# A change to a kernel

A Trainium2 kernel in raw Bass. Each change is traced through the code before it is run; then its result is given, and at the end why.

## The inputs

From the reference program:

~~~python
D_MODEL = 1024
BATCH = 1
SEQ = 512
DEPTH = 2
GRID_W = 64
CTX_LEN = 256
N_MIXERS = 2
GLA_HEADS = 4
GLA_DK = D_MODEL // 2
GLA_DV = D_MODEL
GLA_DK_HEAD = GLA_DK // GLA_HEADS
GLA_DV_HEAD = GLA_DV // GLA_HEADS
GLA_LOW_RANK = 16
GLA_GATE_NORM = 16.0
GLA_CHUNK = 64
ROPE_BASE = 10000.0
NA_HEADS = 16
NA_HEAD_DIM = D_MODEL // NA_HEADS
NA_KH = 8
NA_KW = 16
D_FF = 2816
CONV_W = 3
EPS = 1e-6
MLA_HEADS = 8
QK_NOPE_DIM = 64
QK_ROPE_DIM = 32
QK_HEAD_DIM = QK_NOPE_DIM + QK_ROPE_DIM
V_HEAD_DIM = 64
Q_LORA_RANK = 384
KV_LORA_RANK = 256
ROPE_THETA = 10000.0
Q_BLOCK = 128
RWKV_HEAD_DIM = 64
RWKV_HEADS = 4
RWKV_WIDTH = RWKV_HEADS * RWKV_HEAD_DIM
DECAY_LORA = 64
AAA_LORA = 64
GATE_LORA = 128
MV_LORA = 32
GN_EPS = 64e-5
CONV_WIDTH = 256
CONV_K = 3
D_FF_2 = 4 * D_MODEL
N_BRANCH = 3
NORM_EPS = 1e-6
GATE_COLS = N_BRANCH * D_MODEL
MLA_COLS = Q_LORA_RANK + KV_LORA_RANK + QK_ROPE_DIM
RWKV_COLS = 3 * RWKV_WIDTH + DECAY_LORA + AAA_LORA + GATE_LORA
def setup_inputs(seed=0):
    out = dict(first_inputs(seed))
    for name, value in second_inputs(seed + 1).items():
        if name != "x":
            out[name + "_2"] = value
    return out
def setup_inputs(seed=0):
    import zlib
    import numpy as np
    out = dict(_drawn_inputs(seed))
    spreads = {}
    factors = {'norm1_g': 4.235,
     'norm2_g': 4.04,
     'ffn_conv_b': 6.329,
     'gla_a_b': 3.822,
     'gla_norm_g': 7.955,
     'na_rpb': 8.0,
     'mla_q_a_norm_2': 8.0,
     'mla_kv_a_norm_2': 6.423,
     'mla_q_norm_2': 8.0,
     'mla_k_norm_2': 8.0,
     'rwkv_w2_2': 5.763,
     'rwkv_a0_2': 4.202,
     'rwkv_k_k_2': 2.858,
     'rwkv_k_a_2': 2.706,
     'rwkv_ln_w_2': 3.156,
     'rwkv_ln_b_2': 8.0,
     'rwkv_v_mu_2': 3.514,
     'rwkv_v0_2': 7.405}
    for name, (base, spread) in spreads.items():
        noise = np.random.default_rng([zlib.crc32(name.encode()), seed]).standard_normal(out[name].shape)
        drawn = base * np.exp(spread * noise) if base else spread * noise
        out[name] = __import__('jax').numpy.asarray(drawn.astype(out[name].dtype))
    for name, factor in factors.items():
        out[name] = (out[name] * factor).astype(out[name].dtype)
    return out
~~~

## The kernel

This version passes the check below. Parts that the changes do not touch are left out, as marked.

~~~python
import numpy as np
import concourse.bass as bass
import concourse.mybir as mybir
F32 = mybir.dt.float32
I32 = mybir.dt.int32
FR = mybir.dt.float32r
ALU = mybir.AluOpType
ACT = mybir.ActivationFunctionType
AX = mybir.AxisListType
D = 1024
TL, TC = 512, 256
TA = TL + TC
# ... lines 13 to 27 left out
    at, out = 0, {}
# ... lines 29 to 36 left out
    at, out = 0, {}
# ... lines 38 to 50 left out
        self.sem, self.count, self.end, self.slot, self.bank, self.maker = {}, {}, {}, {}, {}, {}
    def at(self, *key):
        if not key or key[0] is None:
            return None, 0
        if not self.sem:
            return None, 0
        return self.sem[key[0]], self.count[key]
# ... lines 58 to 63 left out
    def then_inc(self, sem, by):
        return self
class Port:
    def __init__(self, name, eng, ev):
        self.name, self.eng, self.ev = name, eng, ev
        self.n, self.seen, self.own = {}, {}, None
    def up(self, name, *key):
        by = 16 if self.name == "sp" else 1
        assert self.ev.maker.setdefault(name, self.name) == self.name, name
        n = self.n[name] = self.n.get(name, 0) + by
        if key or name not in self.ev.count:
            if self.ev.sem:
                assert n <= self.ev.count[(name,) + key], (name, key)
            else:
                self.ev.count[(name,) + key] = n
        if self.name != "sp":
            self.own = (name, n)
        return self.ev.sem.get(name), by
    def wait_ge(self, sem, n):
        if sem is None or n <= self.seen.get(sem.name, 0):
            return
        self.seen[sem.name] = n
        if self.eng is not None:
            self.eng.wait_ge(sem, n)
    def end(self, stage):
        self.ev.end[stage, self.name] = self.own
# ... lines 90 to 96 left out
    def mm(self, o, l, r, start, stop):
        return self.eng.matmul(o, lhsT=l, rhs=r, start=start, stop=stop) if self.eng else Nothing()
    def tr(self, o, i, idn):
        return self.eng.transpose(o, i, idn) if self.eng else Nothing()
    def dma(self, dst, src):
        return self.eng.dma_start(dst, src) if self.eng else Nothing()
    def f(self, o, i, func, bias=0.0, scale=1.0, total=None):
        self.behind()
        return self.eng.activation(o, i, func, bias=bias, scale=scale, accum_out=total) if self.eng else Nothing()
    def tt(self, o, a, b, op):
        self.behind()
        return self.eng.tensor_tensor(o, a, b, op) if self.eng else Nothing()
# ... lines 109 to 113 left out
    def stt(self, o, a, s, b, op0, op1):
        self.behind()
        return self.eng.scalar_tensor_tensor(out=o, in0=a, scalar=s, in1=b, op0=op0, op1=op1) if self.eng else Nothing()
# ... lines 117 to 144 left out
def run(gen):
    for _ in gen:
        pass
class Banks:
    def __init__(self, ev, PS, ids, size, freed):
        self.ev, self.PS, self.ids, self.size, self.freed, self.i = ev, PS, ids, size, freed, 0
# ... lines 151 to 153 left out
        self.ev.bank[key] = (b, self.size)
        before = []
# ... lines 156 to 160 left out
def program(nc, T, out, ctx):
    ev = Events()
    at = ev.at
    VS, NV = vec_spec()
    CS, NC = const_spec()
    NSLOT, SLOT = 3, 2048
# ... lines 167 to 181 left out
    ringr = nc.alloc_sbuf_tensor_at("ring_r", [128, NSLOT * SLOT], FR, offset=ring_at)
    Xr = nc.alloc_sbuf_tensor_at("Xt_r", [128, 8 * TA], FR, offset=x_at)[:, :].rearrange("p (k t) -> p k t", k=8)
    Ar = nc.alloc_sbuf_tensor_at("arow_r", [128, 512], FR, offset=arow_at)
    NBr = nc.alloc_sbuf_tensor_at("NBt_r", [128, 2 * TA], FR, offset=nb_at)
    Ht = ctx.enter_context(nc.sbuf_tensor("Ht", [128, 8 * TA], F32))
    scr = ctx.enter_context(nc.sbuf_tensor("scr", [128, SCR], F32))
    def one_pass(name, o, n):
        return nc.alloc_sbuf_tensor_at(name, [128, n], FR, offset=at_ + 4 * o)
    FF = [one_pass("ffn_h", 0, 16 * TA), one_pass("ffn_g", 16 * TA, 16 * TA), one_pass("ffn_w", 32 * TA, 4 * 2048)]
    GF = [one_pass(n, 8 * TA + o, m) for n, o, m in (("mrg_m", 16 * TL, 8 * TL), ("mrg_n", 8 * TL, 8 * TL))]
# ... lines 192 to 197 stand in the diff
    H = Ht[:, :].rearrange("p (k t) -> p k t", k=8)
# ... lines 199 to 203 left out
    XL = X[:, :, TC:TA]
    H2 = one_pass("h2_h", 4 * TL, 8 * TL)[:, :].rearrange("p (k t) -> p k t", k=8)
# ... lines 206 to 210 left out
        o, _ = VS[name]
# ... lines 212 to 226 left out
    def stream(sp, key, freed, parts):
        i = turn["slot"] % NSLOT
        turn["slot"] += 1
        before = turn["used"].get(i)
        turn["used"][i] = freed
        ev.slot[key] = i
        o = i * SLOT
        if before:
            sp.wait_ge(*at(*before))
        for W, k0, nk, c0, cw in parts:
            v = ring[:, o:o + nk * cw].rearrange("p (k c) -> p k c", k=nk)
            src = W[k0 * 128:(k0 + nk) * 128, c0:c0 + cw].rearrange("(k p) c -> p k c", p=128)
            sp.dma(v, src).then_inc(*sp.up(f"w{i}_in", *key))
            o += nk * cw
        assert o <= (i + 1) * SLOT
    def loaded(*key):
        return at(f"w{ev.slot.get(key, 0)}_in", *key)
    def slot(key, *parts):
        o, got = ev.slot.get(key, 0) * SLOT, []
        for nk, cw in parts:
            got.append(ring[:, o:o + nk * cw].rearrange("p (k c) -> p k c", k=nk))
            o += nk * cw
        return got
# ... lines 250 to 255 left out
    class Split:
# ... lines 257 to 259 left out
        def view(self, j, part):
            W, k0, nk, c0, cw = self.specs[j]
# ... lines 262 to 267 left out
        def act(self, act, upto):
            for j in range(self.made["act"], min(upto, len(self.specs))):
                W, k0, nk, c0, cw = self.specs[j]
# ... lines 271 to 275 left out
        def dve(self, dve, upto):
            for j in range(self.made["dve"], min(upto, len(self.specs))):
                W, k0, nk, c0, cw = self.specs[j]
# ... lines 279 to 282 left out
    def products(pe, ring_, split, j, nk, segs, src, ready, full, freed, half=None):
        wh, wl = split.tiles(j)
# ... lines 285 to 292 left out
        for k in range(nk):
            if half and 2 * k == nk:
                half()
            for t in range(nt):
                c = slice(128 * t, 128 * t + 128)
                for s, (t0, tn) in enumerate(segs):
                    hi, lo = src(k, t0, tn)
# ... lines 300 to 309 left out
        t0, tn = seg
# ... lines 311 to 315 left out
        t0, tn = seg
# ... lines 317 to 329 left out
        for s, (t0, tn) in enumerate(segs):
# ... lines 331 to 336 left out
        for s, (t0, tn) in enumerate(segs):
# ... lines 338 to 355 left out
    def rstd_of(st, s, tn):
        return psum("nx", st, 7, s)[:, 0:tn]
    def norm_dve(dve, st, segs, gain, shift, lo):
        late, z = [], 0
        def low():
            k, s, y = late.pop(0)
            hi_, lo_ = lo(k, *segs[s])
            y = like(y, lo_)
            hi_ = hi_ if len(hi_.shape) == len(lo_.shape) else like(hi_, lo_)
            dve.wait_ge(*at("nh", st, k, s))
            if shift is not None:
                dve.stt(lo_, y, shift(k, s), hi_.bitcast(F32), ALU.add, ALU.subtract).then_inc(*dve.up("nl", st, k, s))
            else:
                dve.tt(lo_, y, hi_.bitcast(F32), ALU.subtract).then_inc(*dve.up("nl", st, k, s))
        for k in range(8):
            for s, (t0, tn) in enumerate(segs):
                dve.wait_ge(*at("rs_full", st, s, "row"))
                y = sqt[z % 2][:, 0:tn]
                z += 1
                dve.stt(y, X[:, k, t0:t0 + tn], gain(k, s), rstd_of(st, s, tn), ALU.mult,
                        ALU.mult).then_inc(*dve.up("nx", st, k, s))
                if late:
                    low()
                late.append((k, s, y))
        while late:
            low()
    def norm_act(act, st, segs, shift, hi):
        z = 0
        for k in range(8):
            for s, (t0, tn) in enumerate(segs):
                act.wait_ge(*at("nx", st, k, s))
                o, y = hi(k, t0, tn)[0], sqt[z % 2][:, 0:tn]
                y = like(y, o)
                z += 1
                if shift is not None:
                    act.f(o, y, ACT.Identity, bias=shift(k, s)).then_inc(*act.up("nh", st, k, s))
                else:
                    act.f(o, y, ACT.Copy).then_inc(*act.up("nh", st, k, s))
    def ada_gain(i, half, col):
        return (lambda k, s: GN[2 * i + half][:, k, col[s]:col[s] + 1],
                lambda k, s: MOD[i][:, 24 * half + k, col[s]:col[s] + 1])
    def ada_sp(sp, i, g0, g1):
        for g in range(g0, g1):
            for half in range(2):
                stream(sp, ("ada", i, g, half), ("ada_pe", "ada_full", i, g, half), [(T["ada_w"][i], 4 * half, 4, g * 512, 512)])
            for _ in range(6):
                yield
    def ada_pe(pe, rg, i, g0, g1):
        for g in range(g0, g1):
            o, before = rg.take("ada_row", i, g)
            emptied(pe, before)
            pe.wait_ge(*at("silu", 1))
            for half in range(2):
                v, = slot(("ada", i, g, half), (4, 512))
                pe.wait_ge(*loaded("ada", i, g, half))
                for k in range(4):
                    t = pe.mm(o[32 * k:32 * k + 32, :], scw[:, 4 * half + k, :], v[:, k, :], half == 0, half == 1)
                t.then_inc(*pe.up("ada_pe", "ada_full", i, g, half))
                yield
            yield
            yield
            o, before = rg.take("ada_mod", i, g)
            emptied(pe, before)
            pe.wait_ge(*at("ada_row", i, g))
            pe.wait_ge(*at("ld_sel"))
            for j in range(4):
                t = pe.mm(o[:, 2 * j:2 * j + 2], arow_[:, 128 * j:128 * j + 128], sel4, True, True)
            t.then_inc(*pe.up("ada_pe", "ada_tr", i, g))
            yield
            yield
    def ada_act(act, i, g0, g1):
        for g in range(g0, g1):
            yield
            yield
            yield
            act.wait_ge(*at("ada_pe", "ada_full", i, g, 1))
            if i + g:
                act.wait_ge(*at("ada_pe", "ada_tr", i - (g < 1), (g - 1) % 12))
            act.f(arow_[:, :], psum("ada_row", i, g), ACT.Copy).then_inc(*act.up("ada_row", i, g))
            yield
            yield
            yield
    def ada_dve(dve, i, g0, g1):
        for g in range(g0, g1):
            yield
            yield
            yield
            yield
            yield
            dve.wait_ge(*at("ada_pe", "ada_tr", i, g))
            dve.wait_ge(*at("ld_sv"))
            dve.tt(MOD[i][:, 4 * g:4 * g + 4, :], psum("ada_mod", i, g)[:, 0:8].rearrange("p (n s) -> p n s", s=2),
                   bc(V(f"ada_b{i}", 4 * g, 4), 2, 2), ALU.add).then_inc(*dve.up("ada_mod", i, g))
            for half, nm in ((0, "norm1_g"), (1, "norm2_g")):
                if g == 6 * half + 3:
                    dve.stt(GN[2 * i + half], MOD[i][:, 24 * half + 8:24 * half + 16, :], 1.0,
                            bc(V(f"{nm}{i}", 0, 8), 2, 2), ALU.add, ALU.mult).then_inc(*dve.up("gn", i, half))
            yield
    ga = Arena()
    O = ga(8 * TA).rearrange("p (k t) -> p k t", k=8)
    slotm, blockm = ga(352), ga(128)
    cosg, sing = ga(TL), ga(TL)
    permg = ga(128)
    g_w2 = ga(1024)
    T1 = NBt[:, 2 * TA:3 * TA]
    QK = [ga(2 * TA).rearrange("p (w t) -> p w t", w=2) for _ in range(2)]
    VB = [ga(6 * 256).rearrange("p (c e) -> p c e", c=6) for _ in range(2)]
    LZ = ga(2 * TA)
    B2 = [ga(2 * TA).rearrange("p (d t) -> p d t", d=2) for _ in range(2)]
    QE = [[ga(TA), ga(TA)], [ga(TA)]]
# ... lines 466 to 474 stand in the diff
    rtmp = ga(TL)
    hq = [NBt[:, e * TA:e * TA + TA] for e in range(2)]
    hd_ = NBt[:, 0:TA]
    scw = ga(256).rearrange("p (k s) -> p k s", k=8)
# ... lines 479 to 488 stand in the diff
    f_steps = [(h, c) for h in range(HG) for c in range(5)]
# ... lines 490 to 500 left out
    def gla_turns(levels, chunks, bg, seen):
# ... lines 502 to 504 left out
        def ready(k):
            while k < len(g_items) and g_items[k][0] not in seen["have"]:
                pump(1)
        for _ in levels(0):
            pump(1)
        for k in range(len(g_items)):
            ready(k + 1)
            e = levels(k + 1) if k + 1 < len(g_items) else iter(())
            for _ in chunks(k):
                next(e, None)
                pump(4)
            if k % 3 == 2:
                seen["fin"].add(g_items[k][0])
            for _ in e:
                pump(4)
        run(bg)
    def both(*gens):
        live = list(gens)
        while live:
# ... lines 524 to 530 stand in the diff
                    yield
                yield from inputs(*a)
                yield from both(project(*a), gates(*a))
                yield from ready(*a)
            elif what == "back":
                yield from back(*a)
                seen["have"].add(a[0])
            elif what == "finish":
# ... lines 539 to 600 stand in the diff
                            yield
                    yield
                o, before = cur["rg"].take("roped", "rope_u", h, q)
                emptied(pe, before)
                pe.wait_ge(*at("gla_made", "g_in", h, q, 1))
                pe.wait_ge(*at("ld_perm_g"))
                pe.mm(o, permg, QK[h % 2][:, q, TC:TA], True, True).then_inc(*pe.up("gla_in_full", "rope_full", h, q))
# ... lines 608 to 620 stand in the diff
        def inputs(h):
            pe.wait_ge(*at("ld_gw2"))
            pe.wait_ge(*at("t1", 1))
            for d in range(2):
                for s, (t0, tn) in enumerate(LC):
                    o, before = cur["rg"].take("z_in", h, d, s)
                    emptied(pe, before)
                    pe.mm(o[:, 0:tn], g_w2[0:32, d * 512 + h * 128:d * 512 + h * 128 + 128], T1[0:32, t0:t0 + tn], True,
                          True).then_inc(*pe.up("decay_full", "z_full", h, d, s))
                yield
            yield
        def gates(h):
            for _ in range(17):
                yield
        def ready(h):
            yield
            yield
        def back(h):
            for n, c in enumerate(back_order):
# ... lines 640 to 646 left out
                if n < 5:
# ... lines 648 to 650 left out
                    pe.wait_ge(*at("gla_made", "g_v", h, 5))
# ... lines 652 to 663 left out
        def levels(k):
            h, seg = g_items[k]
            z = h % 2
            outs = []
            for l in range(LEV + 2):
# ... lines 669 to 681 left out
                if l >= 2:
# ... lines 683 to 686 left out
                    for x, o in enumerate(outs):
                        a = 128 * x
                        if j < 2:
                            hs = SUBS[j]
                            for b in range(0, 128, 2 * hs):
                                lo, hi = slice(b, b + hs), slice(b + hs, b + 2 * hs)
# ... lines 693 to 703 left out
        def chunks(k):
# ... lines 705 to 738 left out
            values(1)
# ... lines 740 to 753 stand in the diff
                yield
                if n == 0:
                    o, before = cur["rg"].take("gla_normed", "fn_v", h)
# ... lines 757 to 762 left out
                    t.then_inc(*pe.up("gla_in_full", "fn_full", h))
                yield
                yield
            for s, (t0, tn) in enumerate(LC):
                o, before = cur["rg"].take("gla_normed", "fn_o", h, s)
                emptied(pe, before)
                pe.wait_ge(*at("gla_normed", "fn_d", h))
                pe.mm(o[:, 0:tn], ones, hd_[:, t0:t0 + tn], True, True).then_inc(*pe.up("gla_in_full", "fn_row", h, s))
                yield
# ... lines 772 to 778 stand in the diff
        act.wait_ge(*at("ld_x"))
        for n in range(8):
            for s, seg in enumerate(LC):
                if n >= 2:
                    act.wait_ge(*at("ss_v" if s == 0 else "ss_p", "g", n - 1, s))
                square_act(act, "g", n, s, seg, s)
# ... lines 785 to 799 stand in the diff
                    if h >= 2:
                        act.wait_ge(*at("o_full", h - 2, 0, 5))
# ... lines 802 to 807 stand in the diff
            for c in range(6):
                yield
                act.wait_ge(*at("gla_in_full", "gv_full", h, c))
# ... lines 811 to 816 stand in the diff
                    act.wait_ge(*at("decay_full", "z_full", h, d, s))
                    act.f(gz(h)[:, d, t0:t0 + tn], psum("z_in", h, d, s)[:, 0:tn], ACT.Identity,
                          bias=V(f"gla_a_b{d}", h)).then_inc(*act.up("z_in", h, d, s))
            yield
        def gates(h):
# ... lines 822 to 826 left out
            act.f(z2, z2, ACT.Ln, bias=1.0).then_inc(*act.up("decay_exp", "l0", h))
            z = h % 2
            for d in (1, 0):
# ... lines 830 to 835 left out
                elif h >= 2:
# ... lines 837 to 843 left out
        def ready(h):
            yield
            yield
# ... lines 847 to 852 stand in the diff
                        act.wait_ge(*at("st_full", h - (n < 2), 1, (n - 2) % 5))
                    act.f(KT[1][n % 2], psum("kt", h, 1, n)[:, 0:128], ACT.Copy).then_inc(*act.up("kt", h, 1, n))
                yield
                if n:
                    cs = slice(c * CH, c * CH + CH)
                    act.wait_ge(*at("o_full", h, 1, n))
                    act.f(O[:, 2 * h:2 * h + 2, cs], psum("o_b", h, n)[:, 0:256].rearrange("p (e t) -> p e t", e=2),
                          ACT.Copy).then_inc(*act.up("o_b", h, n))
                yield
        def levels(k):
# ... lines 863 to 870 left out
        def chunks(k):
            h, seg = g_items[k]
            def key(x):
                c = 2 * seg + x
                if c < 5:
# ... lines 876 to 879 left out
                    act.f(KT[0][i % 2], psum("kt", h, 0, c)[:, 0:128], ACT.Copy).then_inc(*act.up("kt", h, 0, c))
# ... lines 881 to 888 left out
        def finish(h):
            for e_ in range(2):
                k, x = item(h, 5)
                act.wait_ge(*at("o_f", k, x))
                if h:
                    act.wait_ge(*at("gla_in_full", "fn_row", h - 1, 1))
# ... lines 895 to 900 stand in the diff
                if n:
                    act.wait_ge(*at("gla_normed", "og", h, *f_parts[n - 1]))
                else:
                    act.wait_ge(*at("roped", "rope", min(h + 1, 3), 1))
                act.f(rtmp[:, 0:tn], psum("gla_normed", "gu", h, j, s)[:, 0:tn], ACT.Tanh, scale=0.5).then_inc(
                    *act.up("gla_gated", "gr_in", h, j, s))
                yield
                yield
                if n == 0:
                    act.wait_ge(*at("gla_normed", "fn_r", h))
# ... lines 911 to 917 stand in the diff
            square_add(dve, "ss_v", "g", n, 0, LAT, 0)
# ... lines 919 to 933 stand in the diff
                for _ in range(6):
                    yield
                yield
                dve.wait_ge(*at("gla_in_full", "rope_full", h, q))
# ... lines 938 to 945 left out
        def inputs(h):
            for _ in range(3):
                yield
        def gates(h):
# ... lines 950 to 952 left out
            dve.stt(gz(h), gz(h), 0.0, LZ.rearrange("p (d t) -> p d t", d=2), ALU.min, ALU.subtract).then_inc(*dve.up("decay", "ls", h))
# ... lines 954 to 956 left out
            for d in (1, 0):
                lst = CH - 1 if d == 0 else 0
                f = (lambda a: a) if d == 0 else rev
                for c in range(6):
                    cs = slice(c * CH, c * CH + CH)
                    dve.scan(f(B2[z][:, d, cs]), ones, f(gz(h)[:, d, cs]), ALU.add if d == 0 else ALU.subtract).then_inc(*dve.up("decay", "bc"))
# ... lines 963 to 970 left out
                dve.tt(v(kd(h, d)), v(b), bass.AP(b.tensor, b.offset + lst, [list(b.ap[0]), [CH, 6], [0, CH]]),
                       ALU.subtract).then_inc(*dve.up("decay", "dl0", h, d))
# ... lines 973 to 976 left out
        def ready(h):
# ... lines 978 to 982 left out
        def back(h):
# ... lines 984 to 999 left out
        def levels(k):
# ... lines 1001 to 1024 left out
        def chunks(k):
# ... lines 1026 to 1038 left out
            def outputs(x):
# ... lines 1040 to 1048 left out
                if c < 5:
# ... lines 1050 to 1053 left out
                    else:
                        dve.wait_ge(*at("decay_exp", "el", h, 0))
                        dve.stt(S[0][(c + 1) % 2], S[0][c % 2], EL[h % 2][:, 0, c:c + 1], o, ALU.mult, ALU.add).then_inc(*dve.up("st", h, 0, c))
# ... lines 1057 to 1066 left out
        def finish(h):
            for n, (j, s) in enumerate(f_parts):
# ... lines 1069 to 1075 left out
                dve.stt(r, r, 1.0, psum("gla_normed", "gu", h, j, s)[:, 0:tn], ALU.add, ALU.mult).then_inc(*dve.up("gla_normed", "gu", h, j, s))
                dve.stt(o, r, 0.5, o, ALU.mult, ALU.mult).then_inc(*dve.up("gla_normed", "og", h, j, s))
                if n == 0:
                    dve.wait_ge(*at("gla_in_full", "fn_full", h))
# ... lines 1080 to 1086 left out
            for s, (t0, tn) in enumerate(LC):
                yield
                dve.wait_ge(*at("gla_in_full", "fn_row", h, s))
                for e_ in range(2):
                    o = O[:, 2 * h + e_, t0:t0 + tn]
# ... lines 1092 to 1106 stand in the diff
                pool.tt(x, x, cosg, ALU.mult).then_inc(*pool.up("rope_c", h, q))
                yield
                yield
# ... lines 1110 to 1115 stand in the diff
            for _ in range(17):
                yield
        def ready(h):
            z = h % 2
            pool.wait_ge(*at("roped", "rope", h, 1))
            pool.wait_ge(*at("gla_made", "g_v", h, 5))
# ... lines 1122 to 1124 left out
            pool.wait_ge(*at("decay_exp", "kde", h, 0))
            pool.tt(kd(h, 0), QK[z][:, 1, :], kd(h, 0), ALU.mult).then_inc(*pool.up("qe"))
# ... lines 1127 to 1134 stand in the diff
            for l in range(LEV + 2):
                if l < LEV:
# ... lines 1137 to 1146 left out
        def chunks(k):
            for _ in range(6):
# ... lines 1149 to 1159 stand in the diff
    fac = [scr[:, FW + z * TA:FW + z * TA + TA] for z in range(2)]
    f_col = [0, 1]
# ... lines 1162 to 1168 left out
    def ffn_specs(i):
        Wo, W, W2 = (T["gla_w_out"], T["na_w_out"])[i][0], T["ffn_w_in"][i], T["ffn_w_out"][i]
        got = []
        for what, f0, n, nk in ffn_groups(i):
# ... lines 1173 to 1183 left out
    def ffn_split(i):
        last = len(ffn_segs(i)) - 1
# ... lines 1186 to 1201 left out
        if what in ("out", "down"):
# ... lines 1203 to 1205 left out
        return lambda t, s: ("gv", st, f0 + n + t, s)
    def ffn_sp(sp, i):
# ... lines 1208 to 1213 stand in the diff
            if what == "gate" and f0 + n == 0:
                rstd_pe(pe, rg, st, segs, ("ss_p", "ss_p"))
                rows_pe(pe, rg, st, segs)
            src, ready = {"out": (lambda k, t0, tn: mix_at(i, k, t0, tn), lambda k, s: ("mix_lo", i, k, s)),
                          "down": (Gs, lambda k, s: ("g_lo", st, f0 + k, s))}.get(
                              what, (Hs, lambda k, s: ("nl", st, k, s)))
            products(pe, rg, split, j, nk, segs, src, ready, lambda t, s: (st, j, t, s), freed_by(i, j, what, f0, n))
# ... lines 1221 to 1224 left out
    def ffn_act(act, i):
# ... lines 1226 to 1228 left out
        for k in range(8):
            for s, (t0, tn) in enumerate(segs):
                act.f(mix_at(i, k, t0, tn)[0], o_at(i, k, t0, tn), ACT.Copy).then_inc(*act.up("mix_hi", i, k, s))
        def squares(j, what, f0, n, st2):
            for t in range(2):
                for s, seg in enumerate(segs):
                    act.wait_ge(*at("x", st, what, f0, n + t, s))
                    k, z = n + t, x_squares(i, n + t, s)
                    if st2 == "fin":
# ... lines 1238 to 1240 left out
                        act.f(c, X[:, k, seg[0]:seg[0] + seg[1]], ACT.Square, scale=V("final_g", k)).then_inc(*act.up("sqg", k))
# ... lines 1242 to 1249 left out
        for j, (what, f0, n, nk) in enumerate(ffn_groups(i)):
# ... lines 1251 to 1256 left out
            for t in range(2):
                for s, (t0, tn) in enumerate(segs):
# ... lines 1259 to 1268 left out
                    elif what == "value":
# ... lines 1270 to 1272 left out
                        act.f(Gs(n + t, t0, tn)[0], c, ACT.Copy).then_inc(*act.up("g_hi", st, f, s))
# ... lines 1274 to 1284 left out
    def ffn_dve(dve, i):
# ... lines 1286 to 1288 left out
        for k in range(8):
            for s, (t0, tn) in enumerate(segs):
                hi, lo = mix_at(i, k, t0, tn)
                dve.wait_ge(*at("mix_hi", i, k, s))
                dve.tt(lo, o_at(i, k, t0, tn), hi.bitcast(F32), ALU.subtract).then_inc(*dve.up("mix_lo", i, k, s))
        for j, (what, f0, n, nk) in enumerate(ffn_groups(i)):
# ... lines 1295 to 1298 left out
            for t in range(2):
                for s, (t0, tn) in enumerate(segs):
# ... lines 1301 to 1303 left out
                    if what == "gate":
                        dve.wait_ge(*at("cc", st, f, s))
                        dve.stt(c[:, 1:tn], o[:, 0:tn - 1], V(f"conv_w{i}_0", f), c[:, 1:tn], ALU.mult, ALU.add).then_inc(*dve.up("cv"))
                        dve.stt(c[:, 0:tn - 1], o[:, 1:tn], V(f"conv_w{i}_2", f), c[:, 0:tn - 1], ALU.mult,
                                ALU.add).then_inc(*dve.up("cv", st, f, s))
                    elif what == "value":
                        hi, lo = Gs(n + t, t0, tn)
# ... lines 1311 to 1313 left out
                        dve.tt(lo, c, hi.bitcast(F32), ALU.subtract).then_inc(*dve.up("g_lo", st, f, s))
# ... lines 1315 to 1320 stand in the diff
                            dve.wait_ge(*at("sqg", k))
# ... lines 1322 to 1351 left out
    def na_turns(project, spread, scores, flip, values):
        run(project(0))
        scores(0)
        for it, (tl, m) in enumerate(na_work):
            if m == 0:
                bg = project(tl + 1) if tl < 7 else iter(())
# ... lines 1358 to 1368 left out
    def na_sp(sp):
        W = T["na_w_qkv"][0]
# ... lines 1371 to 1376 left out
        for _ in range(3):
            fetch()
        def project(tl):
# ... lines 1380 to 1392 left out
    def na_pe(pe):
        rg = banks(range(8))
# ... lines 1395 to 1397 left out
        cur = {"rg": rg}
        w8 = lambda o, n: NF[2][:, o:o + n].rearrange("p (k c) -> p k c", k=8)
        def three(o, wh, wl, c, k):
            pe.mm(o, wh[:, k, :], nhh[:, k, c], k == 0, False)
            pe.mm(o, wh[:, k, :], nhl[:, k, c], False, False)
            return pe.mm(o, wl[:, k, :], nhh[:, k, c], False, k == 7)
        def qk(tl, parts):
            for what, j, (t0, tn) in parts:
                o_ = 0 if what == "q" else 1024
                wh, wl = w8(o_, 1024), w8(2048 + o_, 1024)
# ... lines 1408 to 1417 left out
        def project(tl):
            pe.wait_ge(*at("na_lo", "qk", tl))
            yield from qk(tl, NQK[:2])
            wh, wl = w8(4096, 1024), w8(5120, 1024)
# ... lines 1422 to 1479 left out
    def na_act(act):
# ... lines 1481 to 1498 left out
        def project(tl):
# ... lines 1500 to 1568 left out
    def na_pool(pool):
        pool.after("f0")
        def split_pool(p, tl):
            o, n = (0, 2048) if p == "qk" else (4096, 1024)
            hi, lo = NF[2][:, o:o + n], NF[2][:, o + n:o + 2 * n]
# ... lines 1574 to 1576 left out
        def project(tl):
# ... lines 1578 to 1588 left out
        rg = banks(range(4, 8))
# ... lines 1590 to 1599 left out
    def final_dve(dve):
# ... lines 1601 to 1613 left out
        for k in range(9):
# ... lines 1615 to 1618 left out
            if k:
                hi, lo = h2_at(k - 1)
# ... lines 1621 to 1635 left out
    def halve_act(act, n, *key):
        o = ev.slot.get(key, 0) * SLOT + 1024
        act.wait_ge(*loaded(*key))
        act.f(ringr[:, o:o + n], raw(key, n), ACT.Copy).then_inc(*act.up("t_hi", *key))
    def halve_pool(pool, n, *key):
        o = ev.slot.get(key, 0) * SLOT
        pool.wait_ge(*at("t_hi", *key))
        pool.tt(ringr[:, o:o + n], raw(key, n), ringr[:, o + 1024:o + 1024 + n].bitcast(F32), ALU.subtract).then_inc(*pool.up("t_lo", *key))
    def tile_pe(pe, l, o, n, key, turns):
        wl, wh = halved(n, *key)
        pe.wait_ge(*at("t_lo", *key))
        for k in range(8):
            hi, lo = h2_at(k)
# ... lines 1649 to 1679 left out
    sa.at = a_at
# ... lines 1681 to 1695 left out
    M_CUT = ((0, 3), (3, 3), (6, 2))
# ... lines 1697 to 1706 left out
        for it, (p, m) in enumerate(m_work):
# ... lines 1708 to 1721 left out
    def nothing(*a):
        pass
    def mla_sp(sp, l):
        W = T["w_in"][l]
        for j, (k0, nk) in enumerate(M_CUT):
# ... lines 1727 to 1799 left out
    def mla_pe(pe, l):
        rg = banks(range(8))
        outs = []
        for j, tiles in ((0, (0, 1, 2)), (1, (0, 1, 2)), (0, (3,)), (1, (3,)), (2, M_ORDER)):
# ... lines 1804 to 1811 left out
            for k in range(k0, k0 + nk):
                pe.wait_ge(*h2_made(l, k))
                hi, lo = h2_at(k)
# ... lines 1815 to 1829 left out
        cur = {"side": side_ring}
# ... lines 1831 to 1924 left out
        k0, nk = M_CUT[j]
# ... lines 1926 to 1932 left out
        wl, wh = m_in_parts(l, j)
        nk = M_CUT[j][1]
# ... lines 1935 to 2157 left out
    ra.at = s_base + 8 * TL
# ... lines 2159 to 2201 left out
        W = T["w_in"][l]
# ... lines 2203 to 2210 left out
        o_, _ = CS["cmf"]
# ... lines 2212 to 2224 left out
        rg = banks(range(8))
# ... lines 2226 to 2410 left out
        rg = turn["rg8"] = banks(range(8))
# ... lines 2412 to 2657 left out
    row = acc[:, 0:TL]
# ... lines 2659 to 2668 left out
        for what, q, n in q_groups():
# ... lines 2670 to 2689 left out
        rg, split = turn["rg8"], q_split(l)
        for j, (what, q, n) in enumerate(q_groups()):
# ... lines 2692 to 2719 left out
        for j, (what, q, n) in enumerate(q_groups()):
# ... lines 2721 to 2765 left out
        for j, (what, q, n) in enumerate(q_groups()):
# ... lines 2767 to 2880 left out
    for name, walk in (("sp", sync), ("pe", tensor), ("act", scalar), ("dve", vector), ("pool", gpsimd)):
        walk(Port(name, None, ev))
    for name in ev.maker:
        ev.sem[name] = ctx.enter_context(nc.semaphore(name))
# ... lines 2885 to 2942 left out
    lo = i[:, None] > i[None, :]
# ... lines 2944 to 2981 left out
    xT = np.concatenate([g["ctx"][0], g["x"][0]], 0).T.reshape(8, 128, TA).transpose(1, 0, 2).reshape(128, 8 * TA)
# ... lines 2983 to 2990 left out
        first = np.clip(q // 8 - 8, 0, 48)
# ... lines 2992 to 3013 left out
    T = {k: nc.dram_tensor("in_" + k, a.shape, mybir.dt.from_np(a.dtype), kind="ExternalInput").ap()
         for k, a in arrays.items()}
# ... lines 3016 to 3019 left out
~~~

## The check

Each version is built for the chip and then run in the instruction-level simulator with its race detector on. The run must end, and the outputs must be finite and agree with the reference within bounds. A version can fail by a data race, a semaphore race, a deadlock, NaN or inf, wrong values, a read of memory that it has not written, or a refusal by the build. The simulator fills memory that was never written with NaN and refuses most reads of bytes that still belong to an earlier tile.

## Change 1, to the kernel above

~~~diff
--- before.py
+++ after.py
@@ -192,6 +192,7 @@
     PF = [one_pass("mix_h", 16 * TA, 8 * TA), one_pass("mix_l", 8 * TA, 8 * TA)]
     NF = [one_pass("na_h", 0, 8 * TA), one_pass("na_l", 8 * TA + 4096, 8 * TA), one_pass("na_w", 8 * TA + 10240, 6144)]
     M_hi = [one_pass("mla_w", 8 * TA, 2 * 2016)] + [one_pass(f"mla_w{l}", 8 * TA + o, 1344) for l, o in enumerate((4032, 13312))]
+    GH = [one_pass("gla_h", 0, 8 * TA)[:, :].rearrange("p (k t) -> p k t", k=8), Xr]
     MF = [one_pass("mlp_h", 4 * TL, 16 * TL), one_pass("mlp_g", 20 * TL, 16 * TL), one_pass("mlp_w", 8 * TA + 21512, 4 * 2048)]
     PS = ctx.enter_context(nc.psum_tensor("PS", [128, 8 * 512], F32))
     X = Xt[:, :].rearrange("p (k t) -> p k t", k=8)
@@ -466,9 +467,11 @@
     KD = [[ga(TA), ga(TA)], [ga(TA)]]
     EL = [ga(12).rearrange("p (d c) -> p d c", d=2) for _ in range(2)]
     Dl = [ga(512) for _ in range(2)]
+    w1_at = 8 * TA + ga.at
     KQ0 = [ga(512) for _ in range(4)]
     KQ = [z.rearrange("p (d t) -> p d t", d=2) for z in KQ0]
     g_w1 = KQ0[0][:, 0:256]
+    w1_hi, w1_lo = (z[:, 0:256] for z in (one_pass("gla_w1h", w1_at + 512, 256), one_pass("gla_w1l", w1_at + 1024, 256)))
     ATT, AM, Rd, Td = [ga(128), ga(128)], ga(352), ga(32), ga(128)
     KT = [[ga(128), ga(128)], [ga(128), ga(128)]]
     S = [[ga(256), ga(256)], [ga(256), ga(256)]]
@@ -479,10 +482,10 @@
     sel4, none32 = ga(2), ga(32)
     LC = (LAT, CTX)
     g_items = [(h, seg) for h in range(HG) for seg in range(3)]
-    BG = [("back", 0), ("ahead", 1), ("ada", 0, 4, 7), ("back", 1),
+    BG = [("back", 0), ("ahead", 1), ("ada", 0, 5, 7), ("back", 1),
           ("finish", 0), ("ahead", 2), ("ada", 0, 7, 10), ("back", 2),
           ("finish", 1), ("ahead", 3), ("ada", 0, 10, 12), ("ada", 1, 0, 1), ("back", 3),
-          ("finish", 2), ("ada", 1, 1, 11)]
+          ("finish", 2), ("ada", 1, 1, 11), ("lead", 3)]
     BG_LAST = (11, 12)
     f_parts = [(j, s) for j in range(2) for s in range(2)]
     back_order = [1, 0, 5, 4, 3, 2]
@@ -524,7 +527,17 @@
             live = [g for g in live if next(g, both) is not both]
             if live:
                 yield
-    def gla_bg(inputs, project, gates, ready, back, finish, ada, seen):
+    def g_tile(nk, *key):
+        o = ev.slot.get(key, 0) * SLOT
+        return [ringr[:, o + p:o + p + 1024].rearrange("p (k c) -> p k c", k=nk) for p in (1024, 0)]
+    def three(pe, o, w, k, t0, tn, first, last):
+        (wh, wl), (hi, lo) = w, GH
+        pe.mm(o, wh, hi[:, k, t0:t0 + tn], first, False)
+        pe.mm(o, wh, lo[:, k, t0:t0 + tn], False, False)
+        return pe.mm(o, wl, hi[:, k, t0:t0 + tn], False, last)
+    def gh_at(k, t0, tn):
+        return [z[:, k, t0:t0 + tn] for z in GH]
+    def gla_bg(inputs, project, gates, ready, back, finish, ada, lead, seen):
         for what, *a in BG:
             if what == "ahead":
                 while a[0] - 2 not in seen["fin"]:
@@ -539,62 +552,74 @@
                 while a[0] not in seen["fin"]:
                     yield
                 yield from finish(*a)
+            elif what == "lead":
+                lead(*a)
             else:
                 yield from ada(*a)
-    def gla_run(levels, chunks, inputs, project, gates, ready, back, finish, ada):
+    def gla_run(levels, chunks, inputs, project, gates, ready, back, finish, ada, lead):
         run(inputs(0))
         run(both(project(0), gates(0)))
         run(ready(0))
         yield
         seen = {"have": {0}, "fin": {-2, -1}}
-        bg = gla_bg(inputs, project, gates, ready, back, finish, ada, seen)
+        bg = gla_bg(inputs, project, gates, ready, back, finish, ada, lead, seen)
         gla_turns(levels, chunks, bg, seen)
         yield
-        run(both(finish(3), ada(1, *BG_LAST)))
+        run(both(ada(1, *BG_LAST), finish(3)))
     def gla_sp(sp):
-        run(ada_sp(sp, 0, 0, 4))
         sp.dma(g_w1, T["gla_w1"][:, :]).then_inc(*sp.up("ld_gw1"))
+        run(ada_sp(sp, 0, 0, 5))
         sp.dma(g_w2[0:32, :], T["gla_w2"][:, :]).then_inc(*sp.up("ld_gw2"))
         for nm, z in (("cos_g", cosg), ("sin_g", sing), ("perm_g", permg), ("slotm", slotm), ("blockm", blockm)):
             const(sp, nm, z).then_inc(*sp.up("ld_" + nm))
         W = T["gla_w_in"][0]
         def project(h):
-            stream(sp, ("g_qk", h), ("gla_in_full", "g_full", h, 1, 1), [(W, 0, 8, h * 128, 128), (W, 0, 8, 512 + h * 128, 128)])
-            stream(sp, ("g_v", h), ("gla_in_full", "gv_full", h, 5), [(W, 0, 8, 1024 + h * 256, 256)])
+            for q in range(2):
+                stream(sp, ("g_qk", h, q), ("gla_in_full", "g_full", h, q, 1), [(W, 0, 8, 512 * q + h * 128, 128)])
+            for e in range(2):
+                stream(sp, ("g_v", h, e), ("gla_in_full", "gv_full", h, 5), [(W, 4 * e, 4, 1024 + h * 256, 256)])
         def finish(h):
-            stream(sp, ("g_r", h), ("gla_in_full", "gr_full", h, 1, 1), [(W, 0, 8, 2048 + h * 256, 256)])
+            for j in range(2):
+                stream(sp, ("g_r", h, j), ("gla_in_full", "gr_full", h, j, 1), [(W, 0, 8, 2048 + h * 256 + j * 128, 128)])
         project(0)
         for what, *a in BG:
             if what == "ada":
                 run(ada_sp(sp, *a))
             else:
-                {"ahead": project, "finish": finish, "back": lambda h: None}[what](*a)
+                {"ahead": project, "finish": finish, "back": lambda h: None, "lead": lambda h: None}[what](*a)
+        run(ada_sp(sp, 1, *BG_LAST))
         finish(3)
-        run(ada_sp(sp, 1, *BG_LAST))
     def gla_pe(pe):
         rg = banks(range(8))
         run(ada_pe(pe, rg, 0, 0, 2))
         rstd_pe(pe, rg, "g", LC, ("ss_v", "ss_p"))
         run(ada_pe(pe, rg, 0, 2, 4))
         rows_pe(pe, rg, "g", LC)
-        pe.wait_ge(*at("ld_gw1"))
-        for s, (t0, tn) in enumerate(LC):
+        outs = []
+        for s in range(2):
             o, before = rg.take("t1", s)
             emptied(pe, before)
-            for k in range(8):
-                pe.wait_ge(*at("h", k, s))
-                t = pe.mm(o[0:32, 0:tn], g_w1[:, 32 * k:32 * k + 32], H[:, k, t0:t0 + tn], k == 0, k == 7)
-            t.then_inc(*pe.up("decay_full", "t1_full", s))
+            outs.append(o)
+        pe.wait_ge(*at("t_lo", "gw1"))
+        fill = ada_pe(pe, rg, 0, 4, 5)
+        for k in range(8):
+            next(fill, None)
+            for s, (t0, tn) in enumerate(LC):
+                pe.wait_ge(*at("nl", "g", k, s))
+                ws = slice(32 * k, 32 * k + 32)
+                t = three(pe, outs[s][0:32, 0:tn], (w1_hi[:, ws], w1_lo[:, ws]), k, t0, tn, k == 0, k == 7)
+                if k == 7:
+                    t.then_inc(*pe.up("decay_full", "t1_full", s))
         cur = {"rg": rg}
         def project(h):
-            wq, wk = slot(("g_qk", h), (8, 128), (8, 128))
-            pe.wait_ge(*loaded("g_qk", h))
-            for q, wt in enumerate((wq, wk)):
+            for q in range(2):
+                wh, wl = g_tile(8, "g_qk", h, q)
+                pe.wait_ge(*at("t_lo", "g_qk", h, q))
                 for s, (t0, tn) in enumerate((CTX, LAT)):
                     o, before = cur["rg"].take("gla_made", "g_in", h, q, s)
                     emptied(pe, before)
                     for k in range(8):
-                        t = pe.mm(o[:, 0:tn], wt[:, k, :], H[:, k, t0:t0 + tn], k == 0, k == 7)
+                        t = three(pe, o[:, 0:tn], (wh[:, k, :], wl[:, k, :]), k, t0, tn, k == 0, k == 7)
                         if k == 7:
                             t.then_inc(*pe.up("gla_in_full", "g_full", h, q, s))
                         if k % 4 == 3:
@@ -608,13 +633,16 @@
                 yield
                 yield
                 yield
-            wv, = slot(("g_v", h), (8, 256))
-            pe.wait_ge(*loaded("g_v", h))
+            wv = [g_tile(4, "g_v", h, e) for e in range(2)]
+            pe.wait_ge(*at("t_lo", "g_v", h, 1))
             for c in range(6):
                 o, before = cur["rg"].take("gla_made", "g_v", h, c)
                 emptied(pe, before)
                 for k in range(8):
-                    t = pe.mm(o[:, 0:256], H[:, k, c * 128:c * 128 + 128], wv[:, k, :], k == 0, k == 7)
+                    (hi, lo), (wh, wl) = gh_at(k, c * 128, 128), wv[k // 4]
+                    pe.mm(o[:, 0:256], hi, wh[:, k % 4, :], k == 0, False)
+                    pe.mm(o[:, 0:256], hi, wl[:, k % 4, :], False, False)
+                    t = pe.mm(o[:, 0:256], lo, wh[:, k % 4, :], False, k == 7)
                 t.then_inc(*pe.up("gla_in_full", "gv_full", h, c))
                 yield
                 yield
@@ -740,14 +768,14 @@
             yield
             yield
         def finish(h):
-            wr, = slot(("g_r", h), (8, 256))
-            pe.wait_ge(*loaded("g_r", h))
             for n, (j, s) in enumerate(f_parts):
                 t0, tn = LC[s]
+                wh, wl = g_tile(8, "g_r", h, j)
+                pe.wait_ge(*at("t_lo", "g_r", h, j))
                 o, before = cur["rg"].take("gla_normed", "gu", h, j, s)
                 emptied(pe, before)
                 for k in range(8):
-                    t = pe.mm(o[:, 0:tn], wr[:, k, 128 * j:128 * j + 128], H[:, k, t0:t0 + tn], k == 0, k == 7)
+                    t = three(pe, o[:, 0:tn], (wh[:, k, :], wl[:, k, :]), k, t0, tn, k == 0, k == 7)
                     if k == 3:
                         yield
                 t.then_inc(*pe.up("gla_in_full", "gr_full", h, j, s))
@@ -772,7 +800,7 @@
             yield
         cur["bg"] = banks([6, 7])
         att_ring, sm_ring = banks([0, 1, 2, 3]), banks([4, 5])
-        for part, _ in enumerate(gla_run(levels, chunks, inputs, project, gates, ready, back, finish, lambda i, a, b: ada_pe(pe, cur["rg"], i, a, b))):
+        for part, _ in enumerate(gla_run(levels, chunks, inputs, project, gates, ready, back, finish, lambda i, a, b: ada_pe(pe, cur["rg"], i, a, b), nothing)):
             cur["rg"] = (banks([6, 7]), banks(range(8)))[part]
         pe.end("gla")
     def gla_act(act):
@@ -785,15 +813,18 @@
         run(ada_act(act, 0, 0, 2))
         rstd_act(act, "g", LC)
         run(ada_act(act, 0, 2, 4))
-        gain, shift = ada_gain(0, 0, [0, 1])
-        for k in range(8):
-            for s, (t0, tn) in enumerate(LC):
-                act.wait_ge(*at("nx", "g", k, s))
-                act.f(H[:, k, t0:t0 + tn], H[:, k, t0:t0 + tn], ACT.Identity, bias=shift(k, s)).then_inc(*act.up("h", k, s))
+        act.wait_ge(*at("ld_gw1"))
+        act.f(w1_hi, g_w1, ACT.Copy).then_inc(*act.up("t_hi", "gw1"))
+        norm_act(act, "g", LC, ada_gain(0, 0, [0, 1])[1], gh_at)
+        run(ada_act(act, 0, 4, 5))
+        halve = lambda *key: halve_act(act, 1024, *key)
+        halve("g_qk", 0, 0)
         def project(h):
             z = h % 2
             for q, scl in enumerate((128 ** -0.5, 1.0)):
                 for s, (t0, tn) in enumerate((CTX, LAT)):
+                    if s == 0:
+                        halve(*(("g_v", h, 0) if q else ("g_qk", h, 1)))
                     yield
                     yield
                     act.wait_ge(*at("gla_in_full", "g_full", h, q, s))
@@ -802,6 +833,8 @@
                     act.f(QK[z][:, q, t0:t0 + tn], psum("gla_made", "g_in", h, q, s)[:, 0:tn], ACT.Copy,
                           scale=scl).then_inc(*act.up("gla_made", "g_in", h, q, s))
                     yield
+                if q:
+                    halve("g_v", h, 1)
                 yield
                 yield
                 yield
@@ -811,6 +844,8 @@
                 act.f(VB[z][:, c, :], psum("gla_made", "g_v", h, c)[:, 0:256], ACT.Copy).then_inc(*act.up("gla_made", "g_v", h, c))
                 yield
         def inputs(h):
+            if h:
+                halve("g_qk", h, 0)
             for d in range(2):
                 yield
                 for s, (t0, tn) in enumerate(LC):
@@ -847,6 +882,8 @@
         def back(h):
             for n, c in enumerate(back_order):
                 yield
+                if n == 4 and h:
+                    halve("g_r", h - 1, 0)
                 if n < 5:
                     act.wait_ge(*at("kt_full", h, 1, n))
                     if h or n >= 2:
@@ -895,6 +932,8 @@
                 act.f(hq[e_], O[:, 2 * h + e_, :], ACT.Square, scale=1 / 16).then_inc(*act.up("gla_gated", "fn_sq", h, e_))
             for n, (j, s) in enumerate(f_parts):
                 t0, tn = LC[s]
+                if n == 0:
+                    halve("g_r", h, 1)
                 yield
                 yield
                 act.wait_ge(*at("gla_in_full", "gr_full", h, j, s))
@@ -911,7 +950,7 @@
                     act.f(rs8[:, 0:6], rs8[:, 0:6], ACT.Sqrt).then_inc(*act.up("gla_gated", "fn_rs", h))
             for _ in range(3):
                 yield
-        run(gla_run(levels, chunks, inputs, project, gates, ready, back, finish, lambda i, a, b: ada_act(act, i, a, b)))
+        run(gla_run(levels, chunks, inputs, project, gates, ready, back, finish, lambda i, a, b: ada_act(act, i, a, b), lambda h: halve("g_r", h, 0)))
         act.end("gla")
     def gla_dve(dve):
         for n in range(1, 8):
@@ -919,15 +958,11 @@
         run(ada_dve(dve, 0, 0, 2))
         rstd_dve(dve, "g", LC)
         run(ada_dve(dve, 0, 2, 4))
-        gain, shift = ada_gain(0, 0, [0, 1])
-        for k in range(8):
-            for s, (t0, tn) in enumerate(LC):
-                dve.wait_ge(*at("rs_full", "g", s, "row"))
-                dve.stt(H[:, k, t0:t0 + tn], X[:, k, t0:t0 + tn], gain(k, s), rstd_of("g", s, tn), ALU.mult,
-                        ALU.mult).then_inc(*dve.up("nx", "g", k, s))
+        norm_dve(dve, "g", LC, *ada_gain(0, 0, [0, 1]), gh_at)
         for s, (t0, tn) in enumerate(LC):
             dve.wait_ge(*at("decay_full", "t1_full", s))
             dve.cp(T1[0:32, t0:t0 + tn], psum("t1", s)[0:32, 0:tn]).then_inc(*dve.up("t1", s))
+        run(ada_dve(dve, 0, 4, 5))
         def project(h):
             for q in range(2):
                 x = QK[h % 2][:, q, TC:TA]
@@ -1092,15 +1127,22 @@
                     dve.stt(o, o, V("gla_norm_g", e_), psum("gla_normed", "fn_o", h, s)[:, 0:tn], ALU.mult, ALU.mult).then_inc(
                         *dve.up("gla_normed", "fn_o", h, s))
             yield
-        run(gla_run(levels, chunks, inputs, project, gates, ready, back, finish, lambda i, a, b: ada_dve(dve, i, a, b)))
+        run(gla_run(levels, chunks, inputs, project, gates, ready, back, finish, lambda i, a, b: ada_dve(dve, i, a, b), nothing))
         dve.end("gla")
     def gla_pool(pool):
         for n in range(1, 8):
             square_add(pool, "ss_p", "g", n, 1, CTX, 1)
+        pool.wait_ge(*at("t_hi", "gw1"))
+        pool.tt(w1_lo, g_w1, w1_hi.bitcast(F32), ALU.subtract).then_inc(*pool.up("t_lo", "gw1"))
+        halve = lambda *key: halve_pool(pool, 1024, *key)
+        halve("g_qk", 0, 0)
         def project(h):
             for q in range(2):
                 x = QK[h % 2][:, q, TC:TA]
-                for _ in range(7):
+                halve(*(("g_v", h, 0) if q else ("g_qk", h, 1)))
+                for n in range(7):
+                    if n == 6 and q:
+                        halve("g_v", h, 1)
                     yield
                 pool.wait_ge(*at("gla_in_full", "rope_full", h, q))
                 pool.wait_ge(*at("ld_cos_g"))
@@ -1110,6 +1152,8 @@
             for c in range(12):
                 yield
         def inputs(h):
+            if h:
+                halve("g_qk", h, 0)
             for _ in range(3):
                 yield
         def gates(h):
@@ -1127,8 +1171,10 @@
             pool.tt(qe(h, 0), QK[z][:, 0, :], qe(h, 0), ALU.mult).then_inc(*pool.up("qe", h, 0))
             yield
         def back(h):
-            for _ in range(18):
-                yield
+            for n in range(18):
+                yield
+                if n == 12 and h:
+                    halve("g_r", h - 1, 0)
         def levels(k):
             h, seg = g_items[k]
             qk = QK[h % 2]
@@ -1149,11 +1195,13 @@
                 yield
         def finish(h):
             for t in range(19):
+                if t == 0:
+                    halve("g_r", h, 1)
                 yield
         def ada(i, a, b):
             for _ in range(6 * (b - a)):
                 yield
-        run(gla_run(levels, chunks, inputs, project, gates, ready, back, finish, ada))
+        run(gla_run(levels, chunks, inputs, project, gates, ready, back, finish, ada, lambda h: halve("g_r", h, 0)))
         pool.end("gla")
     FCUTS = [(0, 8), (8, 8), (16, 6)]
     FW = 32 * TA + 4 * SLOT - 8 * TA
@@ -1208,6 +1256,10 @@
         split = ffn_split(i)
         for j in range(len(split.specs)):
             split.load(sp, j)
+            if i == 0 and j == 1:
+                sp.wait_ge(*at("gla_in_full", "gr_full", 3, 1, 1))
+                for k in range(0, 8, 2):
+                    sp.dma(X[:, k:k + 2, :], T["xT"][:, k * TA:k * TA + 2 * TA].rearrange("p (k t) -> p k t", k=2)).then_inc(*sp.up(f"ld_x{k}"))
     def ffn_pe(pe, i):
         st, segs, rg, split = f"f{i}", ffn_segs(i), banks(range(8)), ffn_split(i)
         for j, (what, f0, n, nk) in enumerate(ffn_groups(i)):
@@ -1315,6 +1367,8 @@
                     else:
                         k, x = n + t, X[:, n + t, t0:t0 + tn]
                         gate = MOD[i][:, (16 if what == "out" else 40) + k, f_col[s]:f_col[s] + 1]
+                        if what == "out" and i == 0:
+                            dve.wait_ge(*at(f"ld_x{k & 6}"))
                         dve.stt(x, o, gate, x, ALU.mult, ALU.add).then_inc(*dve.up("x", st, what, f0, k, s))
                         if what == "down" and f0 == 16 and i and k:
                             c = rstd[:, t0:t0 + tn]
~~~

### Trace

1. Hunks in order.
 - `GH` pairs `gla_h` (Ht, by `one_pass` offset 0) with `Xr` (the bytes of X).
 - `w1_hi`/`w1_lo` lie over the KQ0 region.
 - BG starts ada at 5 and gains `("lead", 3)`.
 - New helpers are `g_tile`, `three` and `gh_at`; the last `both` puts ada first.
 - SP: `g_w1` goes first, weights go into 1024-word half slots, and ada(1,11) comes before finish(3).
 - PE: three products per k, and ada group 4 is woven into t1.
 - ACT/Pool: `halve` calls with `t_hi`/`t_lo`. DVE: `norm_dve` replaces the in-place norm.
 - `ffn_sp` reloads X with semaphores `ld_x0/2/4/6`, and DVE waits on them.

2. Placement of `w1_hi`. `w1_at = 8 * TA + ga.at` is taken just before KQ0. With scr following Ht, KQ0[0] is w1_at..+512 and holds `g_w1` in its first 256 words. `w1_hi` at +512 is KQ0[1], and `w1_lo` at +1024 is KQ0[2]. They are disjoint. Writer to reader: DMA, `ld_gw1`, ACT writes hi, `t_hi`, Pool writes lo, `t_lo`, PE waits `at("t_lo", "gw1")`. Later use of KQ0 in `levels` needs q/k data, whose matmuls follow t1 on PE, and matmuls complete in program order. Closed. The Arena and `at_` lines are left out.

3. Does `norm_dve` destroy X before it is read? At z=0 DVE reads X[0,s0] into sqt[0]. At z=1 it reads X[0,s1] into sqt[1], then `low()` waits `nh(0,0)` and writes lo over X[0,s0], already read. At z=2 sqt[0] is overwritten after `nh(0,0)` was waited, so ACT has read it; `low` for z=0 also came earlier on DVE. The last `low` is drained by `while late`. ACT's squares of X precede `rs_full` through ss and the PE rows. Each stt/tt calls `self.behind()`, whose body is left out. The same sqt scheme carries the FFN norm. sqt's definition is left out.

4. Removed waits: `at("h", k, s)` is replaced on PE by `at("nl", "g", k, s)`. `nl` comes after `nh`, so it covers hi and lo. Project and finish matmuls come after t1 on PE, which has waited for all sixteen.

5. Can `fill` deadlock? The nexts at k=0 and 1 issue both halves of ada 4; k=2 and 3 are idle yields; at k=4 PE waits `ada_row(0,4)`. ACT reaches it after `norm_act`, which needs only `nx` from DVE, and DVE needs only `nh`. ACT then waits `ada_full(0,4,1)`, issued at k=1, and `ada_tr(0,3)`. No cycle. The seventh next finishes the generator, and `None` absorbs the rest. The t1, row and mod takes are four consecutive ring entries of eight, so they are distinct banks. DVE takes ada 4 after the t1 copies, and PE's t1 does not need it.

6. Ring at start: ada groups 0..4 use streams 0..9. `g_qk(0,0)` is 10 and reuses the slot of 7, ada(3,1). `g_qk(0,1)` is 11, after ada(4,0). `g_v(0,0)` is 12, after ada(4,1). `g_v(0,1)` is 13, after `g_qk(0,0)`, freed by `g_full(0,0,1)`. ACT halves `g_v(0,1)` only after waiting `g_full(0,1,1)`, so the load is possible. A slot holds raw/lo at 0..1023 and hi at 1024..2047, and `g_tile` returns p=1024 then 0, that is hi and lo. The v pieces are 4x256 = 1024 words. Fits.

7. Middle trip, h=2. Streams go ada(6,0), ada(6,1), g_r(0,0), g_r(0,1), g_qk(2,0), g_qk(2,1). g_qk(2,1) follows g_r(0,0), freed in finish(0), before project(2). ACT halves at project steps 0, 9 and 15; Pool halves at 0, then 9 (seven yields plus two), then 9+6=15. PE needs the v pieces at 18. In `back`, ACT at n=4 has passed 12+1=13 yields, and Pool at n=12 after its yield has also passed 13. The engines stay in one logical order, so no wait points forward.

8. Slot overwrite: is a new DMA ordered behind ACT and Pool? SP waits on the PE completion, and PE waited on `t_lo`, which follows `t_hi`. For v, PE waits only `t_lo(g_v,h,1)`, a higher count from the same Pool queue than piece 0. Covered.

9. The tail. SP issues ada(1,11,0), ada(1,11,1), g_r(3,0), g_r(3,1). g_r(3,0) reuses ada(1,10,1), finished before `lead(3)` halves it. g_r(3,1) reuses ada(1,11,0). ACT in finish(3) halves g_r(3,1) at its first step, which needs PE to have issued ada(1,11,0). With `both(ada(1, *BG_LAST), finish(3))`, PE issues that half before its finish step. The suspected cycle does not form; the swap of arguments is what closes it.

10. X reload. SP waits `gr_full(3,1,1)`. `f_parts` ends at (1,1), so that matmul is the last reader of lo, and PE's earlier reads are complete by then. Four DMAs write pairs k=0,2,4,6, each with its own semaphore of 16. DVE waits `ld_x{k & 6}` for `what == "out"`: k=0 gives 0, k=5 gives 4, k=7 gives 6. Does the DMA come too late? It sits after loads 0 and 1, whose slots are freed by ada/g_r work, so it does not depend on the first x result. ACT squares wait on `x`. The first load of X and the key `xT` in `arrays` are left out, though `xT` is laid out as `128, 8 * TA`, which matches.

11. Legality: all operands of the new products are float32r tiles, and the low parts are written through such views. Pool touches SBUF only. Output widths are at most 512 fp32, one bank each as the Trainium skill's PSUM page requires. t1 groups sit in two banks and ada in others, so no start flag clears another's bits. `nothing`, `halve_act` and `halve_pool` are defined before the walks run. At most four more names (`ld_x*`) join the semaphores while `h` goes; the total cannot be formed.

12. Values: hi*hi, lo*hi and hi*lo are summed, and only lo*lo is missing, so accuracy stays near fp32. For v the pairing is hi·wh, hi·wl, lo·wh, with `wv[k // 4]` and `k % 4` correct for k=0, 3, 4, 7.

13. Weighing: no fault was found in the printed lines. The riskiest new access is lo written over X, closed by the `gr_full(3,1,1)` wait and the `ld_x{k & 6}` waits. The next is the final slot reuse, closed by ada being first in `both`. The remaining risk lies in left-out placements such as sqt. The forecast is a pass.

Verdict before the run: it passes the check (chance of passing: 80 in 100).

### Result

The version passed the check.

## Why change 1 passed

A near version failed with a semaphore race:

~~~text
SemaphoreRace: DVE (I-27844) waits for semaphore $115 ld_x2 >= 16, which can be met by SP (I-230) (incremented it to 16) and also by SP (I-237) (incremented it to 128): on hardware the wait may pass after either.
~~~

From that version to this one:

~~~diff
--- before.py
+++ after.py
@@ -1259,6 +1259,6 @@
             if i == 0 and j == 1:
                 sp.wait_ge(*at("gla_in_full", "gr_full", 3, 1, 1))
-                for k in range(8):
-                    sp.dma(X[:, k, :], T["xT"][:, k * TA:k * TA + TA]).then_inc(*sp.up("ld_x2", k))
+                for k in range(0, 8, 2):
+                    sp.dma(X[:, k:k + 2, :], T["xT"][:, k * TA:k * TA + 2 * TA].rearrange("p (k t) -> p k t", k=2)).then_inc(*sp.up(f"ld_x{k}"))
     def ffn_pe(pe, i):
         st, segs, rg, split = f"f{i}", ffn_segs(i), banks(range(8)), ffn_split(i)
@@ -1369,5 +1369,5 @@
                         gate = MOD[i][:, (16 if what == "out" else 40) + k, f_col[s]:f_col[s] + 1]
                         if what == "out" and i == 0:
-                            dve.wait_ge(*at("ld_x2", k))
+                            dve.wait_ge(*at(f"ld_x{k & 6}"))
                         dve.stt(x, o, gate, x, ALU.mult, ALU.add).then_inc(*dve.up("x", st, what, f0, k, s))
                         if what == "down" and f0 == 16 and i and k:
~~~

The split of the normed activations puts their low half on X's bytes through `Xr`, so X has to be fetched again before the residual adds. The easiest place to break it is that reload: several DMAs in flight and a reader that wants each piece early. Here four DMAs each cover two k rows and increment `f"ld_x{k}"`, that is `ld_x0`, `ld_x2`, `ld_x4` and `ld_x6`. Each semaphore gets one increment of 16, and DVE waits for its own pair through `ld_x{k & 6}`, so 16 can only mean that pair has landed. Before that, `sp.wait_ge(*at("gla_in_full", "gr_full", 3, 1, 1))` holds the reload behind the last matmul that reads the low half.

The near version sent eight DMAs on one `ld_x2`, reaching 16 × 8 = 128, with waits at 16, 32 and so on. The message says DVE's wait for 16 "can be met by SP (I-230)" and also by SP (I-237), which brings it to 128. The rule comes from the message and agrees with the Trainium skill's DMA page: DMAs in flight that share a semaphore mix their per-engine increments, so a partial count does not say which has landed. On a chip that version could read stale X; not run.

The trace in hindsight. Step 10 decided it: "each with its own semaphore of 16", with `k & 6` mapping 0, 5 and 7 to 0, 4 and 6. It did not spell out that a shared count would be ambiguous.

Step 5 says "DVE needs only `nh`"; `norm_dve` also waits for `rs_full`. On PE, `rstd_pe` and `rows_pe` are called before the t1 loop and `fill`, so there is still no cycle. Step 13 says "lo written over X, closed by the `gr_full(3,1,1)` wait"; that wait guards the opposite access, the reload over lo. Writing lo over X is ordered by DVE's earlier read and the `nh` wait, as in step 3.

Step 9 says "the swap of arguments is what closes it". The printed lines do not show that: PE's first step of `finish(3)` waits for `t_lo` of `g_r(3,0)`, which does not need ada group 11, and it yields at `k == 3`. PE would therefore reach ada(1,11,0) with either order of arguments.

Steps 2 and 3 rested on left-out placements (`at_`, the arena, `sqt`), and step 10 on the left-out loads of the split. The pass settles those for the simulator.

To carry over. When a change reloads a buffer with several DMAs that a reader awaits piece by piece, check that no two in flight share a semaphore whose partial count is waited on, and that the reload itself waits for the last reader of the bytes it replaces.
